# A change to a kernel

A Trainium2 kernel in raw Bass. Each change is traced through the code before it is run; then its result is given, and at the end why.

## The inputs

From the reference program:

~~~python
D_MODEL = 2048
BATCH = 1
SEQ = 256
DEPTH = 1
GRID_W = 64
CTX_LEN = 256
N_MIXERS = 3
N_LAYERS_A = (DEPTH + 2) // N_MIXERS
N_LAYERS_B = (DEPTH + 1) // N_MIXERS
N_LAYERS_C = DEPTH // N_MIXERS
NORM_EPS = 1e-6
ROPE_THETA = 10000.0
SSM_D_INNER = 2 * D_MODEL
SSM_HEAD_DIM = 64
SSM_HEADS = SSM_D_INNER // SSM_HEAD_DIM
SSM_STATE = 128
SSM_GROUPS = 8
SSM_CONV = 3
SSM_CHUNK = 128
SSM_CONV_DIM = SSM_D_INNER + 2 * SSM_GROUPS * SSM_STATE
SSM_IN_DIM = SSM_D_INNER + SSM_CONV_DIM + 2 * SSM_HEADS
HEAD_DIM = 128
WIN_HEADS = D_MODEL // HEAD_DIM
WIN_KV_HEADS = 4
WINDOW = 128
BLOCK = 128
DIFF_HEADS = D_MODEL // (2 * HEAD_DIM)
MOE_GROUPS = 4
MOE_EXPERTS_PER_GROUP = 8
MOE_EXPERTS = MOE_GROUPS * MOE_EXPERTS_PER_GROUP
MOE_TOP_K = 2
MOE_D_FF = D_MODEL // 4
MOE_BLOCK = 128
F32 = jnp.float32
kernel_name = "hybrid_ssd_swa_diffattn_hmoe_dit"
~~~

The reference program's inputs, by name, type and shape:

~~~text
x: float32 [1, 256, 2048]
c: float32 [1, 2048]
ctx: float32 [1, 256, 2048]
c_ctx: float32 [2048]
ada_w: float32 [1, 2048, 12288]
ada_b: float32 [1, 12288]
norm_g: float32 [1, 2, 2048]
ssm_w_in: float32 [1, 2048, 10368]
ssm_conv_w: float32 [1, 3, 6144]
ssm_conv_b: float32 [1, 6144]
ssm_a_log: float32 [1, 2, 64]
ssm_dt_bias: float32 [1, 2, 64]
ssm_d: float32 [1, 64]
ssm_norm_g: float32 [1, 4096]
ssm_w_out: float32 [1, 4096, 2048]
win_w_qkv: float32 [0, 2048, 3072]
win_q_g: float32 [0, 128]
win_k_g: float32 [0, 128]
win_sinks: float32 [0, 16]
win_w_out: float32 [0, 2048, 2048]
diff_w_qkv: float32 [0, 2048, 6144]
diff_q_g: float32 [0, 128]
diff_k_g: float32 [0, 128]
diff_lam: float32 [0, 4, 128]
diff_subln_g: float32 [0, 256]
diff_w_out: float32 [0, 2048, 2048]
moe_w_group: float32 [1, 2048, 4]
moe_b_group: float32 [1, 4]
moe_w_expert: float32 [1, 2048, 32]
moe_b_expert: float32 [1, 32]
moe_w_gate: float32 [1, 32, 2048, 512]
moe_w_up: float32 [1, 32, 2048, 512]
moe_w_down: float32 [1, 32, 512, 2048]
~~~

## The kernel

This version passes the check below. Parts that the changes do not touch are left out, as marked.

~~~python
from contextlib import ExitStack
import numpy as np
import concourse.bass as bass
from concourse import mybir
F32 = mybir.dt.float32
F32R = mybir.dt.float32r
I32 = mybir.dt.int32
U32 = mybir.dt.uint32
ALU = mybir.AluOpType
ACT = mybir.ActivationFunctionType
AX_X = mybir.AxisListType.X
P = 128
EPS = 1e-6
NEG = -1.0e30
CHUNKS = [("B", 0), ("C", 0), ("x", 0), ("z", 0), ("z", 1), ("x", 1), ("z", 2), ("z", 3), ("x", 2), ("x", 3)]
NCH = len(CHUNKS)
CONV_AT = {0: 0, 1: 1, 2: 2, 5: 3, 8: 4, 9: 5}
TURN_AT = {0: 0, 2: 1, 5: 2, 8: 3, 9: 4}
NCONV, NTURN = len(CONV_AT), len(TURN_AT)
TURN_BEFORE = {0: -1, 2: 1, 5: 0, 8: 2, 9: 3}
NADA = 8
ADA_STEP = {0: 0, 1: 1, 2: 2, 3: 3, 5: 4, 6: 5, 7: 6, 8: 7}
LOADS = [("w", 0)] + [t for n in range(NCH - 1) for t in [("w", n + 1)] + ([("a", ADA_STEP[n])] if n in ADA_STEP else [])]
RAW = 3
SLOTS = 64
def build(nc, t):
    D = t["x"].shape[2]
    L = t["x"].shape[1]
    LC = t["ctx"].shape[1]
    T = L + LC
    KC = D // P
    TT = L // P
    DI = t["ssm_norm_g"].shape[1]
    IC = DI // P
    HEADS = t["ssm_d"].shape[1]
    CD = t["ssm_conv_w"].shape[2]
    GN = (CD - DI) // 2
    GROUPS = GN // P
    R = HEADS // GROUPS
    GC = IC // GROUPS
# ... lines 41 to 45 left out
    ADA1 = 2 * KC
    ADA2 = 4 * KC
    NB1 = ADA1 // 4
    assert L == 256 and LC == 256 and R == 8 and GC == 4 and ADA2 == NADA * GROUPS and TT == 2
    FRONT = ADA1 + 1
    FSLOT = [0, 1, 2, 3, 4, 5, 6] * 2 + [7, 8, 3, 4, 5, 6, 7, 8, 3, 4, 5, 6, 7, 8, 4, 6, 7, 8, 4]
    FNTH = [FSLOT[:pos].count(FSLOT[pos]) for pos in range(len(FSLOT))]
    PRE = RAW * FSLOT.count(0)
    assert len(FSLOT) == FRONT and FSLOT.count(0) == FSLOT.count(1) == FSLOT.count(2)
    BLOCK_PAIRS = [(j, NB1 // 2 + j) for j in range(NB1 // 2)]
    A1_ORDER = [blk for pair in BLOCK_PAIRS for blk in pair]
    DT_POS = 4 * NB1 // 2
# ... lines 58 to 63 stand in the diff
    NQ = 4
    NT = 2 * NQ + FC
    WC = 3 * P
    w_in = t["ssm_w_in"][0].rearrange("(k p) n -> p k n", p=P)
# ... lines 68 to 74 stand in the diff
    Z0, X0, B0, C0, DT0 = 0, DI, 2 * DI, 2 * DI + GN, 2 * DI + 2 * GN
    def w_in_at(g, n):
        kind, c = CHUNKS[n]
        return {"z": Z0 + 512 * g + P * c, "x": X0 + 512 * g + P * c, "B": B0 + P * g, "C": C0 + P * g}[kind]
    def conv_col(g, n):
        kind, c = CHUNKS[n]
        return {"x": GC * g + c, "B": IC + g, "C": IC + GROUPS + g}[kind]
    with ExitStack() as ctx:
        def sb(name, shape, dt=F32):
            return ctx.enter_context(nc.sbuf_tensor(name, shape, dt))
        def sem(name):
            return ctx.enter_context(nc.semaphore(name))
        ident = sb("ident", [P, P])
        ones = sb("ones", [P, P])
# ... lines 89 to 93 left out
        adab = packs[:, 0, 0:96]
        g0col, g1col = packs[:, 1, 96:112], packs[:, 1, 112:128]
        ngcol = packs[:, 2, 96:128]
# ... lines 97 to 102 left out
        arow = sb("arow", [P, 512])
# ... lines 104 to 108 left out
        ssq = sb("ssq", [P, 8])
        rms = sb("rms", [P, 8])
        rstd = sb("rstd", [P, 8])
# ... lines 112 to 117 left out
        def at(name, kb, shape, dt=F32):
            size = int(np.prod(shape[1:])) * 4
            assert kb * KB + size <= ARENA, name
            return nc.alloc_sbuf_tensor_at(name, shape, dt, offset=base + int(kb * KB))
        hTh = at("hTh", 0, [P, KC, T], F32R)
        hTl = at("hTl", 32, [P, KC, T], F32R)
        raw = at("raw", 64, [P, RAW, D])
        whi = at("whi", 88, [P, 2, D], F32R)
        wlo = at("wlo", 104, [P, 2, D], F32R)
# ... lines 127 to 132 left out
        zs = at("zs", 164, [P, GC, L])
        dx = at("dx", 168, [P, GC, L])
        st = at("st", 172, [P, 2, 512])
        bT = at("bT", 176, [P, L])
        cT = at("cT", 177, [P, L])
# ... lines 138 to 147 stand in the diff
        prow = at("prow", 184, [P, 3, P])
        sqr0 = at("sqr0", 186, [P, D])
        dtw = at("dtw", 120, [P, 8, T])
# ... lines 151 to 168 stand in the diff
        iota_r = at("iota_r", 194, [P, RPAD])
        strict = at("strict", 193, [P, P])
        iota_e = at("iota_e", 51, [P, NE])
        rt = at("rt", 48, [P, TT, 11, NE])
        pick = at("pick", 186, [P, TT, 3, NE])
# ... lines 174 to 185 stand in the diff
        gsb = at("gsb", 28, [P, FF])
        gTb = at("gTb", 184, [P, L])
# ... lines 188 to 194 left out
        banks = [ctx.enter_context(nc.psum_tensor(f"bank{i}", [P, 512], F32)) for i in range(8)]
        TURN, CBK, STK = banks[3], banks[4], [banks[5], banks[4]]
# ... lines 197 to 203 stand in the diff
        s_x = [sem(f"s_xin{i}") for i in range(2)]
        s_fr = [sem(f"s_fr{i}") for i in range(6)]
        s_const = sem("s_const")
        s_raw = [sem(f"s_raw{i}") for i in range(RAW)]
# ... lines 208 to 210 left out
        s_mean = sem("s_mean")
# ... lines 212 to 217 left out
        s_ada = [sem(f"s_adaq{i}") for i in range(4)]
# ... lines 219 to 222 left out
        s_hi = sem("s_hi")
        s_lo = sem("s_lo")
        s_win = sem("s_win")
        s_wh = sem("s_wh")
        s_drain = sem("s_drain")
        s_cvA = sem("s_cvA")
        s_cvB = sem("s_cvB")
        s_th = sem("s_th")
        s_prod = sem("s_prod")
        s_T = sem("s_T")
        s_Tev = sem("s_Tev")
# ... lines 234 to 255 left out
        s_st = sem("s_st")
        s_stev = sem("s_stev")
# ... lines 258 to 263 stand in the diff
        s_azero = sem("s_azero")
        s_asum = sem("s_asum")
        s_adaev = sem("s_adaev")
        s_ads = sem("s_ads")
        s_yld = [sem(f"s_yld{i}") for i in range(GROUPS)]
# ... lines 269 to 283 stand in the diff
        s_h2 = sem("s_h2")
        s_h2h = sem("s_h2h")
# ... lines 286 to 323 left out
        def a_view(slot):
            return raw[:, slot, :].rearrange("p (k n) -> p k n", k=4)
# ... lines 326 to 333 left out
        def raw_of(pos):
            return pos % RAW
# ... lines 336 to 341 left out
        def _(sp):
            def front_load(pos):
                if pos == DT_POS:
                    src = w_in[:, :, DT0:DT0 + P]
                    dst = front_tile(pos).rearrange("p (k n) -> p k n", k=KC)
                else:
                    a = pos - (pos > DT_POS)
                    src = ada_tile(A1_ORDER[a // 4], a % 4)
                    dst = front_tile(pos).rearrange("p (k n) -> p k n", k=4)
# ... lines 351 to 369 left out
            def slot_free(g, pos, first):
# ... lines 371 to 377 left out
                if kind == "w":
                    sp.wait_ge(s_lo, NCH * bg + (n + 2))
                else:
                    for i in range(4):
                        sp.wait_ge(s_ada[i], NADA * bg + (ADA1 + n + 1))
            def group_loads(g, first=False):
                for pos, (kind, n) in enumerate(LOADS):
# ... lines 385 to 387 left out
                    if kind == "w" and CHUNKS[n] == ("z", 0):
                        src = w_in[:, :, bass.ds(g * 256 + g * 256, P)]
                    elif kind == "w":
                        src = w_in[:, :, bass.ds(w_in_at(g, n), P)]
                    else:
                        src = ada_tile(2 * g + (NB1 + n // 4), n % 4)
                    sp.dma_start(a_view(raw_of(pos)) if kind == "a" else w_view(raw, raw_of(pos)), src).then_inc(s_raw[raw_of(pos)], 16)
            group_loads(0, first=True)
            with sp.Fori(1, GROUPS) as g:
# ... lines 397 to 429 stand in the diff
                             src[e, :, QW * q:QW * q + QW, :].rearrange("o p c n -> (o p) c n")).then_inc(s_wt[j], 16)
# ... lines 431 to 437 stand in the diff
                if j == 6:
# ... lines 439 to 441 left out
                up_gate(slice(0, 1), j)
            sp.wait_ge(s_xg, KC)
            for f in range(FC):
                down(slice(0, 1), f)
# ... lines 446 to 459 left out
            for q in range(4 * TT):
                nb, tt = q % 4, q // 4
                sp.wait_ge(s_acc2, nblk * (4 * TT) + (4 + q + 1))
                sp.dma_start(t["out"][0, tt * P:(tt + 1) * P, nb * 512:nb * 512 + 512], x1[:, tt, nb * 512:nb * 512 + 512]).then_inc(s_out[q % 2], 16)
# ... lines 464 to 466 left out
        def _(pool):
            pool.memset(ident[:, :], 0.0).then_inc(s_const, 1)
            pool.memset(ones[:, :], 1.0).then_inc(s_const, 1)
# ... lines 470 to 476 left out
            pool.affine_select(out=tri_lo[:, :], in_=ones[:, :], compare_op=ALU.is_ge, fill=0.0, base=0,
# ... lines 478 to 480 left out
            for i in range(2):
                rows = slice(HEADS * i, HEADS * (i + 1))
                pool.dma_start(cum_d[rows, :], dtw[rows, 6, 0:L]).then_inc(s_yst[i], 16)
            for i in range(2):
                pool.wait_ge(s_yst[i], 16)
            def load_bc(s, hf):
                for d in range(2):
# ... lines 488 to 524 stand in the diff
                      allow_small_or_imprecise_dtypes=True).then_inc(s_iota, 1)
            pool.affine_select(out=strict[:, :], in_=ones[:, :], compare_op=ALU.is_gt, fill=0.0, base=0,
# ... lines 527 to 529 left out
        def _(act):
# ... lines 531 to 546 left out
            act.activation(cth[:, :, :], cvec[:, :, :], ACT.Tanh).then_inc(s_cvec, 1)
# ... lines 548 to 575 left out
            act.activation(whi[:, 0, :], front_tile(DT_POS), ACT.Copy).then_inc(s_hi, 1)
# ... lines 577 to 580 left out
            def conv_first(g, n):
                width = T if CHUNKS[n][0] in "Bx" else L
                act.wait_ge(s_win, NCH * g + (n + 2))
                if not (isinstance(g, int) and g == 0 and n < 2):
                    act.wait_ge(s_prod, NCH * g + (n - 1))
                col = conv_col(g, n)
                act.activation(cv[:, n % 2, 0:width], banks[(n + 1) % 2][:, 0:width], ACT.Identity,
                               scale=tapc[:, 1, bass.ds(col, 1)], bias=tapc[:, 3, bass.ds(col, 1)]).then_inc(s_cvA, 1)
# ... lines 589 to 591 left out
            act.activation(dtw[:, 1, :], dtw[:, 1, :], ACT.Exp, scale=-1.0).then_inc(s_dexp, 1)
# ... lines 593 to 597 left out
            act.activation(dtw[:, 3, :], dtw[:, 2, :], ACT.Ln).then_inc(s_dln, 1)
# ... lines 599 to 607 stand in the diff
                if n == 0:
                    act.activation(btok[:, :, :], TURN[:, 0:2 * P].rearrange("p (t n) -> p t n", t=2), ACT.Copy).then_inc(s_Tev, 1)
                else:
                    c = CHUNKS[n][1]
                    act.activation(xtok[:, :, P * c:P * c + P], TURN[:, :].rearrange("p (t n) -> p t n", t=4), ACT.Copy).then_inc(s_Tev, 1)
            def decays(s, hf):
# ... lines 614 to 617 left out
                if hf == 1:
                    for h in range(2):
                        act.wait_ge(s_y[h], GC * s + 2)
                act.activation(ce[:, :, :], bc[:, :, :], ACT.Exp).then_inc(s_ebc, 1)
            def steps(g, w, ssd):
                s = g - 1
                for n in range(NCH):
                    if w and n in (4, 9):
                        ada_row(g, n // 9)
                    if w and n + 1 < NCH and not (isinstance(g, int) and g == 0 and n < 2):
                        conv_hi(g, n + 1)
# ... lines 629 to 634 stand in the diff
                        tanh_of(g, n - 1)
                    if n == 0 and ssd:
                        tanh_of(s, NCH - 1)
                    if w and n in CONV_AT:
                        if not (isinstance(g, int) and g == 0 and n == 0):
                            conv_first(g, n)
                    if ssd and n == 0:
                        turn_store(s, 8)
                    if ssd and n == 1:
                        turn_store(s, 9)
                    if ssd and n == 2:
                        act.wait_ge(s_st, s + 1)
                        act.activation(st[:, 0, :], STK[0][:, :], ACT.Copy)
                        act.activation(st[:, 1, :], STK[1][:, :], ACT.Copy).then_inc(s_stev, 1)
                    if w and n in (2, 4, 7):
                        turn_store(g, {2: 0, 4: 2, 7: 5}[n])
            def ada_row(g, j):
                for i in range(4):
                    act.wait_ge(s_ada[i], NADA * g + (ADA1 + 4 * j + 4))
                if not (isinstance(g, int) and g == 0 and j == 0):
                    act.wait_ge(s_asum, 2 * g + j)
                act.activation(arow[:, :], ADAK[:, :], ACT.Copy).then_inc(s_adaev, 1)
            steps(0, True, False)
            with act.Fori(1, GROUPS - 1) as g:
# ... lines 659 to 677 stand in the diff
            act.activation(rms[:, 6:8], ssq[:, 4:6], ACT.Sqrt).then_inc(s_rms, 1)
            for k in range(1, KC, 2):
                act.wait_ge(s_h2t, k + 1)
                act.activation(h2T[:, k, :], banks[k % 2][:, 0:L], ACT.Copy).then_inc(s_h2tA, 1)
            for tt in range(TT):
                act.activation(h2h[:, tt, :], h2[:, tt, :], ACT.Copy).then_inc(s_h2h, 1)
# ... lines 684 to 690 left out
            for k in range(1, KC, 2):
                act.wait_ge(s_xg, k + 1)
                act.activation(xgT[:, k, 0:ROWS], banks[4 + k % 4][:, :], ACT.Copy).then_inc(s_xgA, 1)
            act.wait_ge(s_tab, 1)
            nblk = act.value_load(itab[0:1, 2 * P:2 * P + 1], min_val=2, max_val=P)
            def expert(b):
                for h in range(2):
                    act.wait_ge(s_gu[h], b * NQ + NQ)
                act.activation(gsb[:, :], banks[0][:, :], ACT.Copy).then_inc(s_gc, 1)
# ... lines 700 to 706 left out
        def _(dve):
# ... lines 708 to 757 left out
            def rest(k):
                dve.wait_ge(s_hh, k + 1)
                dve.tensor_tensor(hTl[:, k, :], xnT[:, k, :], hTh[:, k, :].bitcast(F32), ALU.subtract).then_inc(s_hl, 1)
# ... lines 761 to 766 left out
            def lo(m, slot, raw_tile, free=True):
                dve.wait_ge(s_hi, m + 1)
# ... lines 769 to 774 stand in the diff
            ada_rows(2)
# ... lines 776 to 778 left out
            conv_lo(0, 0)
# ... lines 780 to 783 left out
            dve.memset(ADAK[:, :], 0.0).then_inc(s_azero, 1)
            conv_lo(0, 1)
            def store(g, n):
                kind, c = CHUNKS[n]
                dve.wait_ge(s_th, NCH * g + (n + 1))
                if kind == "C":
                    if not (isinstance(g, int) and g == 0):
                        dve.wait_ge(s_cb, g)
                    dst, w = cT[:, :], L
# ... lines 793 to 803 stand in the diff
                    dve.wait_ge(s_prod, NCH * g + (n + 1))
                    dve.tensor_copy(bT[:, :], slx[:, n % 2, 0:L]).then_inc(s_bT, 1)
            def skip_term(g, n):
                c = CHUNKS[n][1]
                dve.wait_ge(s_prod, NCH * g + (n + 1))
                dve.tensor_scalar(dx[:, c, :], slx[:, n % 2, 0:L], dcol[:, bass.ds(GC * g + c, 1)], None, ALU.mult).then_inc(s_dx, 1)
            def differences(s, hf):
                i = 2 * s + (hf + 1)
                dve.wait_ge(s_bc, 32 * i)
                if hf == 1:
                    for h in range(2):
                        dve.wait_ge(s_y[h], GC * s + 2)
# ... lines 816 to 837 left out
            def scaled_x(s):
                dve.wait_ge(s_Tev, NTURN * s + NTURN)
# ... lines 840 to 849 left out
            def finish(s, c):
# ... lines 851 to 860 stand in the diff
                dve.tensor_tensor(cbm[:, 0, 0:P], c0[:, 0:P], tri_up[:, :], ALU.mult)
# ... lines 862 to 866 left out
            def drain(g, n):
                kind = CHUNKS[n][0]
                slot, bank = n % 2, banks[(n + 1) % 2]
                if kind == "z":
                    dve.wait_ge(s_win, NCH * g + (n + 2))
                    dve.tensor_scalar(cv[:, slot, 0:L], bank[:, 0:L], 0.5, None, ALU.mult).then_inc(s_drain, 1)
# ... lines 873 to 882 left out
                dve.scalar_tensor_tensor(o[:, :, 0:L - 1], u[:, :, 1:L], tapc[:, 2, bass.ds(col, 1)], o[:, :, 0:L - 1],
                                         ALU.mult, ALU.add).then_inc(s_drain, 1)
# ... lines 885 to 911 left out
            dve.tensor_tensor(dtw[:, WX, 0:LC], dtw[:, WX, 0:LC], dtw[:, SP_, L:T], ALU.mult).then_inc(s_dec, 1)
# ... lines 913 to 918 left out
            def steps(g, w, ssd):
                s = g - 1
# ... lines 921 to 928 stand in the diff
                        dve.tensor_copy(tokg[:, :, :, :], tokm[:, :, :, bass.ds(R * s, R)]).then_inc(s_tg, 1)
                        dve.wait_ge(s_prod, NCH * s + 2)
# ... lines 931 to 933 left out
                    if ssd and n == 4:
# ... lines 935 to 937 left out
                    if ssd and n == 7:
# ... lines 939 to 961 left out
                    if ssd and n == 1:
                        scaled_x(s)
            def ada_columns(g, j):
                dve.wait_ge(s_asum, 2 * g + (j + 1))
                col = packs[:, 0, bass.ds(GROUPS * g + (ADA1 + 4 * j), 4)]
                dve.tensor_tensor(col, ADAC[:, 8 * j:8 * j + 8:2], col, ALU.add).then_inc(s_ads, 1)
            dve.wait_ge(s_const, 6)
            steps(0, True, False)
            with dve.Fori(1, GROUPS - 1) as g:
# ... lines 971 to 1010 stand in the diff
            dve.reciprocal(rstd[:, 6:8], rms[:, 6:8]).then_inc(s_rstd, 1)
            dve.wait_ge(s_rstd, 3)
            for tt in range(TT):
                dve.scalar_tensor_tensor(h2[:, tt, :], x1[:, tt, :], rstd[:, 6 + tt:7 + tt], scale_b[:, :],
                                         ALU.mult, ALU.mult).then_inc(s_h2a, 1)
                dve.wait_ge(s_h2a, tt + 1)
                dve.tensor_tensor(h2[:, tt, :], h2[:, tt, :], shift_b[:, :], ALU.add).then_inc(s_h2, 1)
# ... lines 1018 to 1118 left out
            def add_rows(b, tt):
                for nb in range(4):
                    cols = slice(512 * nb, 512 * nb + 512)
# ... lines 1122 to 1157 left out
        def _(pe):
# ... lines 1159 to 1240 left out
            def turn(g, n):
                i = NTURN * g + TURN_AT[n]
                pe.wait_ge(s_prod, NCH * g + (n + 1))
                if not (isinstance(g, int) and g == 0 and n == 0):
                    pe.wait_ge(s_Tev, i)
                if n == 0:
                    tiles = [(0, L), (1, L + P)]
                else:
                    tiles = [(q, P * q) for q in range(4)]
                for q, a in tiles:
                    last = pe.transpose(TURN[:, P * q:P * q + P], slx[:, n % 2, a:a + P], ident[:, :])
                last.then_inc(s_T, 1)
# ... lines 1253 to 1282 left out
            def c_times_b(g):
                pe.wait_ge(s_bT, g + 1)
                pe.wait_ge(s_prod, NCH * g + 2)
                if isinstance(g, int) and g == 0:
                    pe.wait_ge(s_tokm, 1)
                else:
                    pe.wait_ge(s_stev, g)
# ... lines 1290 to 1292 left out
            def ada_tile_sum(g, j):
                pos = POS[("a", j)]
                pe.wait_ge(s_raw[raw_of(pos)], raw_count(group_raw(g), pos))
                if j % 4 == 0:
                    if isinstance(g, int) and g == 0 and j == 0:
                        pe.wait_ge(s_azero, 1)
                    else:
                        pe.wait_ge(s_ads, 2 * g + j // 4)
                for i in range(4):
                    pe.matmul(ADAK[32 * i:32 * i + 2, :], cvec[:, 4 * (j % 4) + i, :], a_view(raw_of(pos))[:, i, :],
                              start=(j % 4 == 0), stop=(j % 4 == 3), tile_position=(0, 32 * i)).then_inc(s_ada[i], 1)
            def ada_columns(g, j):
                pe.wait_ge(s_adaev, 2 * g + (j + 1))
# ... lines 1306 to 1314 stand in the diff
                        if isinstance(g, int) and g == 0 and n == 1:
                            pe.wait_ge(s_dtx, 1)
                        else:
                            pe.wait_ge(s_drain, NCH * g + (n - 1))
# ... lines 1319 to 1325 stand in the diff
                    if w and n in (2, 4, 7):
                        turn(g, {2: 0, 4: 2, 7: 5}[n])
                    if ssd and n in (3, 6):
# ... lines 1329 to 1336 left out
            steps(0, True, False)
            with pe.Fori(1, GROUPS - 1) as g:
# ... lines 1339 to 1368 stand in the diff
                    pe.wait_ge(s_h2tV if k % 2 == 0 else s_h2tA, k // 2)
                for tt in range(TT):
                    last = pe.transpose(banks[k % 2][:, P * tt:P * tt + P], h2[:, tt, P * k:P * k + P], ident[:, :])
# ... lines 1372 to 1467 left out
    shape = _np.shape(inputs["x"])
# ... lines 1469 to 1472 left out
~~~

## The check

Each version is built for the chip and then run in the instruction-level simulator with its race detector on. The run must end, and the outputs must be finite and agree with the reference within bounds. A version can fail by a data race, a semaphore race, a deadlock, NaN or inf, wrong values, a read of memory that it has not written, or a refusal by the build. The simulator fills memory that was never written with NaN and refuses most reads of bytes that still belong to an earlier tile. The race detector takes semaphore waits and drains, with what follows from them, as order. Queue order serves between TensorE's matmuls and transposes, except in the row-tile case below; on another engine it does not order a compute instruction's write after an earlier compute instruction's read, whatever the distance. It also counts as data races, when nothing orders them, two engines on one PSUM bank and 32-partition quadrant, reads included; two matmuls from different row tiles of one tiling mode into one bank and quadrant; and two Pool instructions in which different Q7 cores both read or both write the same 16 partitions, the cores being counted from each operand's start partition. A wait on an engine's compute instruction covers its earlier compute instructions. Most reads of SBUF or PSUM bytes last written under another tensor's name are refused, padding included.

## Change 1, to the kernel above

~~~diff
--- before.py
+++ after.py
@@ -58,6 +58,11 @@
     SMALL = 9
     assert PRE % RAW == 0 and len(LOADS) % RAW == 0
     OUT0 = PRE + len(LOADS) * GROUPS
+    OTILES = [(nb, q) for nb in range(2) for q in range(GROUPS - 1)] + [(0, GROUPS - 1), (1, GROUPS - 1)]
+    OTILES += [(nb, q) for nb in range(2, 4) for q in range(GROUPS)]
+    NOT = len(OTILES)
+    OLAST = {nb: max(i for i, x in enumerate(OTILES) if x[0] == nb) for nb in range(4)}
+    M_END = 1 + NCH * GROUPS + NOT
     M_OUT = 1 + NCH * GROUPS
     HALF = R // 2
     QW = KC // 4
@@ -68,7 +73,7 @@
     ada_w = t["ada_w"][0].rearrange("(k p) n -> p k n", p=P)
     def ada_tile(blk, q):
         return ada_w[:, 4 * q:4 * q + 4, bass.ds(512 * blk, 512)]
-    w_out = t["ssm_w_out"][0].rearrange("(k p) n -> k p n", p=P)
+    w_out = t["ssm_w_out"][0].rearrange("(k p) n -> p k n", p=P)
     w_gate = t["moe_w_gate"][0].rearrange("e (p c) n -> e p c n", c=KC)
     w_up = t["moe_w_up"][0].rearrange("e (p c) n -> e p c n", c=KC)
     w_down = t["moe_w_down"][0].rearrange("e (f p) n -> e p f n", p=P)
@@ -138,10 +143,12 @@
         cT2 = at("cT2", 178, [P, L])
         btok = at("btok", 179, [P, TT, P])
         cv = at("cv", 180, [P, 2, T])
-        th = at("th", 184, [P, 2, T])
+        th = at("th", 184, [P, 2, L])
+        yhb = at("yhb", 186, [P, 2, L], F32R)
         slx = at("slx", 188, [P, 2, T])
         cbm = at("cbm", 192, [P, 2, WC])
         ybuf = at("ybuf", 195, [P, 2, L])
+        ylb = at("ylb", 195, [P, 2, L], F32R)
         xrows = at("xrows", 120, [P, 4, D])
         fr = [at(f"fr{i}", kb, [P, D]) for i, kb in enumerate((16, 24, 48, 56, 136, 144))]
         xnT = at("xnT", 152, [P, KC, T])
@@ -151,18 +158,17 @@
         a1rows = at("a1rows", 186, [P, 2, 512])
         cpad = at("cpad", 194, [P, KC, 32])
         drow = at("drow", 196, [P, HEADS])
-        yraw = at("yraw", 0, [P, IC, L])
-        yh = at("yh", 32, [P, IC, L], F32R)
-        yl = at("yl", 120, [P, IC, L], F32R)
+        yh = at("yh", 0, [P, IC, L], F32R)
+        yl = at("yl", 32, [P, IC, L], F32R)
         ysq = at("ysq", 152, [P, 2, L])
-        a2row = at("a2row", 154, [ADA2, P])
-        a2c = at("a2c", 156, [P, ADA2])
+        a2c = arow[:, 0:ADA2]
+        a2row = arow[0:ADA2, P:2 * P]
         gate_b = at("gate_b", 164, [P, D])
         scale_b = at("scale_b", 172, [P, D])
         shift_b = at("shift_b", 180, [P, D])
-        x1 = at("x1", 0, [P, TT, D])
-        h2 = at("h2", 16, [P, TT, D])
-        sqr1 = at("sqr1", 120, [P, D])
+        x1 = at("x1", 136, [P, TT, D])
+        h2 = at("h2", 120, [P, TT, D])
+        sqr1 = at("sqr1", 52, [P, D])
         h2T = at("h2T", 32, [P, KC, L])
         rw = at("rw", 188, [P, KC, NG + NE])
         rbias = at("rbias", 190.5, [P, NG + NE])
@@ -174,12 +180,12 @@
         rs = at("rs", 184, [P, 12, NE])
         ridx = at("ridx", 187, [P, TT, 2, 8], U32)
         onehot = at("onehot", 32, [P, TT, ROWS], F32R)
-        h2h = at("h2h", 120, [P, TT, D], F32R)
-        h2l = at("h2l", 136, [P, TT, D], F32R)
+        h2h = at("h2h", 0, [P, TT, D], F32R)
+        h2l = at("h2l", 16, [P, TT, D], F32R)
         tokdiag = at("tokdiag", 36, [P, TT, 4, P])
         tokrow = at("tokrow", 40, [P, 4, L])
         xgT = at("xgT", 52, [P, KC, RPAD])
-        wt = [at(f"wt{j}", kb, [P, D]) for j, kb in enumerate((88, 96, 104, 112, 152, 160, 168, 176, 120, 128, 136, 144))]
+        wt = [at(f"wt{j}", kb, [P, D]) for j, kb in enumerate((88, 96, 104, 112, 152, 160, 168, 176, 120, 128, 0, 8))]
         osb = at("osb", 16, [P, 2, 512])
         gate5_h = at("gate5_h", 24, [P, 2, 512])
         xe = at("xe", 44, [P, KC, SLOTS])
@@ -197,7 +203,8 @@
         ADAK = banks[2]
         ADAC = banks[2][:, 0:16]
         cum_d = nc.dram_tensor("cum_d", (P, L), F32, kind="Internal").ap()
-        y_d = nc.dram_tensor("y_d", (DI, L), F32, kind="Internal").ap()
+        yh_d = nc.dram_tensor("yh_d", (DI, L), F32R, kind="Internal").ap()
+        yl_d = nc.dram_tensor("yl_d", (DI, L), F32R, kind="Internal").ap()
         mod_d = nc.dram_tensor("mod_d", (ADA2, P), F32, kind="Internal").ap()
         s_pack = sem("s_pack")
         s_small = sem("s_small")
@@ -258,6 +265,8 @@
         s_y = [sem(f"s_y{h}") for h in range(2)]
         s_fin1 = sem("s_fin1")
         s_fin2 = sem("s_fin2")
+        s_fin3 = sem("s_fin3")
+        s_yout = sem("s_yout")
         s_yst = [sem(f"s_yst{i}") for i in range(2)]
         s_a1e = sem("s_a1e")
         s_a1T = sem("s_a1T")
@@ -269,15 +278,13 @@
         s_ysq = sem("s_ysq")
         s_yss = sem("s_yss")
         s_yt = sem("s_yt")
-        s_yh = sem("s_yh")
-        s_yl = sem("s_yl")
+        s_ysum = sem("s_ysum")
         s_a2 = sem("s_a2")
         s_a2T = sem("s_a2T")
         s_a2r = sem("s_a2r")
         s_mod = sem("s_mod")
         s_modb = sem("s_modb")
         s_xres = sem("s_xres")
-        s_wo = sem("s_wo")
         s_x1a = sem("s_x1a")
         s_x1 = sem("s_x1")
         s_h2a = sem("s_h2a")
@@ -397,33 +404,32 @@
                 group_loads(g)
             def y_load(g):
                 for i in range(2):
-                    sp.wait_ge(s_yst[i], 16 * 2 * (g + 1) + 16)
-                sp.dma_start(yraw[:, GC * g:GC * g + GC, :],
-                             y_d[512 * g:512 * g + 512, :].rearrange("(c p) t -> p c t", p=P)).then_inc(s_yld[g], 16)
-            sp.wait_ge(s_win, M_OUT)
-            for g in range(GROUPS - 1):
-                y_load(g)
-            for k in range(IC):
-                if k < RAW:
-                    bk, bn = LOADS[len(LOADS) - RAW + k]
+                    sp.wait_ge(s_yst[i], 16 * 4 * (g + 1) + 16)
+                for src, dst in ((yh_d, yh), (yl_d, yl)):
+                    sp.dma_start(dst[:, GC * g:GC * g + GC, :],
+                                 src[512 * g:512 * g + 512, :].rearrange("(c p) t -> p c t", p=P)).then_inc(s_yld[g], 16)
+            for i, (nb, q) in enumerate(OTILES):
+                if i < RAW:
+                    bk, bn = LOADS[len(LOADS) - RAW + i]
                     if bk == "w":
                         sp.wait_ge(s_lo, NCH * (GROUPS - 1) + bn + 2)
                     else:
-                        for i in range(4):
-                            sp.wait_ge(s_ada[i], NADA * (GROUPS - 1) + ADA1 + bn + 1)
+                        for c in range(4):
+                            sp.wait_ge(s_ada[c], NADA * (GROUPS - 1) + ADA1 + bn + 1)
                 else:
-                    sp.wait_ge(s_lo, M_OUT + k - RAW + 1)
-                sp.dma_start(raw[:, (OUT0 + k) % RAW, :], w_out[k]).then_inc(s_raw[(OUT0 + k) % RAW], 16)
-                if k == 2:
+                    sp.wait_ge(s_lo, M_OUT + i - RAW + 1)
+                sp.dma_start(a_view(raw_of(OUT0 + i)), w_out[:, 4 * q:4 * q + 4, 512 * nb:512 * nb + 512]).then_inc(s_raw[raw_of(OUT0 + i)], 16)
+                if i == RAW - 1:
+                    sp.wait_ge(s_win, M_OUT)
+                    for g in range(GROUPS - 1):
+                        y_load(g)
+                if i == OLAST[0] - 1:
                     y_load(GROUPS - 1)
-                    sp.wait_ge(s_fin2, IC)
+                    sp.dma_start(x1[:, :, :], t["x"][0].rearrange("(t p) d -> p t d", p=P)).then_inc(s_xres, 16)
                     sp.dma_start(rw[:, :, 0:NG], t["moe_w_group"][0].rearrange("(k p) n -> p k n", p=P)).then_inc(s_rwl, 16)
                     sp.dma_start(rw[:, :, NG:NG + NE], t["moe_w_expert"][0].rearrange("(k p) n -> p k n", p=P)).then_inc(s_rwl, 16)
                     sp.dma_start(rbias[:, 0:NG], t["moe_b_group"][0].partition_broadcast(P)).then_inc(s_rwl, 16)
                     sp.dma_start(rbias[:, NG:NG + NE], t["moe_b_expert"][0].partition_broadcast(P)).then_inc(s_rwl, 16)
-            sp.wait_ge(s_yl, IC)
-            sp.wait_ge(s_yss, IC)
-            sp.dma_start(x1[:, :, :], t["x"][0].rearrange("(t p) d -> p t d", p=P)).then_inc(s_xres, 16)
             def up_gate(e, j):
                 src, q = (w_gate, w_up)[j % 2], j // 2
                 sp.dma_start(wt[j][:, :].rearrange("p (c n) -> p c n", c=QW),
@@ -431,7 +437,7 @@
             def down(e, f):
                 sp.dma_start(wt[2 * NQ + f][:, :], w_down[e, :, f:f + 1, :].rearrange("o p f n -> (o p) (f n)")
                              ).then_inc(s_wt[2 * NQ + f], 16)
-            sp.wait_ge(s_wo, IC)
+            sp.wait_ge(s_win, M_END)
             for j in range(2 * NQ):
                 if j == 4:
                     sp.wait_ge(s_x1, 4 * TT)
@@ -488,37 +494,46 @@
                     src = cum_d[bass.ds(R * s + (d * HEADS + HALF * hf), HALF), :].rearrange("a b -> (a b)").partition_broadcast(P)
                     dst = bc[:, d * HALF:(d + 1) * HALF, :].rearrange("p a b -> p (a b)")
                     pool.dma_start(dst, src).then_inc(s_bc, 16)
-            def group_io(s):
+            def bc_other_half(s):
                 pool.wait_ge(s_seg, 2 * s + 1)
                 pool.wait_ge(s_ebc, 2 * s + 1)
                 load_bc(s, 1)
+            def y_stores(s):
                 for c in range(GC):
-                    pool.wait_ge(s_fin2, GC * s + c + 1)
-                    pool.dma_start(y_d[bass.ds(512 * s + P * c, P), :], ybuf[:, c % 2, :]).then_inc(s_yst[c % 2], 16)
+                    pool.wait_ge(s_yout, GC * s + c + 1)
+                    pool.dma_start(yh_d[bass.ds(512 * s + P * c, P), :], yhb[:, c % 2, :]).then_inc(s_yst[c % 2], 16)
+                    pool.dma_start(yl_d[bass.ds(512 * s + P * c, P), :], ylb[:, c % 2, :]).then_inc(s_yst[c % 2], 16)
             load_bc(0, 0)
             with pool.Fori(0, GROUPS - 1) as s:
-                group_io(s)
+                bc_other_half(s)
+                y_stores(s)
                 pool.wait_ge(s_seg, 2 * s + 2)
                 pool.wait_ge(s_ebc, 2 * s + 2)
                 load_bc(s + 1, 0)
-            group_io(GROUPS - 1)
+            bc_other_half(GROUPS - 1)
             pool.wait_ge(s_a2r, 1)
             pool.dma_start(mod_d[:, :], a2row[:, :]).then_inc(s_mod, 16)
+            y_stores(GROUPS - 1)
             pool.wait_ge(s_mod, 16)
-            pool.wait_ge(s_fin2, IC)
+            for i in range(2):
+                pool.wait_ge(s_yst[i], 16 * 4 * GROUPS + 16)
             for i, dst in enumerate((gate_b, shift_b, scale_b)):
                 pool.dma_start(dst[:, :], mod_d[KC * i:KC * i + KC, :].rearrange("a b -> (a b)").partition_broadcast(P)).then_inc(s_modb, 16)
             for k in range(IC):
                 if k % GC == 0:
-                    pool.wait_ge(s_yld[k // GC], 16)
+                    pool.wait_ge(s_yld[k // GC], 32)
+                if k > 0:
+                    pool.wait_ge(s_yss, k)
+                yk = ysq[:, 1 if k == 0 else 0, :]
+                pool.tensor_tensor(yk, yh[:, k, :].bitcast(F32), yl[:, k, :].bitcast(F32), ALU.add).then_inc(s_ysum, 1)
+                pool.wait_ge(s_ysum, k + 1)
                 if k == 0:
-                    pool.tensor_tensor(ysq[:, 1, :], yraw[:, 0, :], yraw[:, 0, :], ALU.mult).then_inc(s_yss, 1)
+                    pool.tensor_tensor(yk, yk, yk, ALU.mult).then_inc(s_yss, 1)
                     continue
-                pool.wait_ge(s_yss, k)
-                pool.tensor_tensor(ysq[:, 0, :], yraw[:, k, :], yraw[:, k, :], ALU.mult).then_inc(s_ysq, 1)
+                pool.tensor_tensor(yk, yk, yk, ALU.mult).then_inc(s_ysq, 1)
                 pool.wait_ge(s_ysq, k)
                 pool.tensor_tensor(ysq[:, 1, :], ysq[:, 1, :], ysq[:, 0, :], ALU.add).then_inc(s_yss, 1)
-            pool.wait_ge(s_wo, IC)
+            pool.wait_ge(s_win, M_END)
             pool.iota(iota_r[:, :], pattern=[[1, RPAD]], base=0, channel_multiplier=0,
                       allow_small_or_imprecise_dtypes=True).then_inc(s_iota, 1)
             pool.iota(iota_e[:, :], pattern=[[1, NE]], base=0, channel_multiplier=0,
@@ -599,9 +614,22 @@
             act.wait_ge(s_cumr, 1)
             act.activation(dtw[:, 7, 0:LC], dtw[:, 6, L:T], ACT.Exp, scale=-1.0, bias=tot[:, 0:1]).then_inc(s_dw, 1)
             def tanh_of(g, n):
-                w = T if CHUNKS[n][0] in "Bx" else L
                 act.wait_ge(s_drain, NCH * g + (n + 1))
-                act.activation(th[:, n % 2, 0:w], cv[:, n % 2, 0:w], ACT.Tanh).then_inc(s_th, 1)
+                if CHUNKS[n][0] in "Bx":
+                    if not (isinstance(g, int) and (g == 0 and TURN_BEFORE[n] <= 0)):
+                        act.wait_ge(s_T, NTURN * g + TURN_BEFORE[n])
+                    act.activation(slx[:, n % 2, :], cv[:, n % 2, :], ACT.Tanh).then_inc(s_th, 1)
+                else:
+                    act.activation(th[:, n % 2, :], cv[:, n % 2, 0:L], ACT.Tanh).then_inc(s_th, 1)
+            def out_hi(i):
+                nb, q = OTILES[i]
+                m = M_OUT + i
+                act.wait_ge(s_raw[raw_of(OUT0 + i)], 16 * ((OUT0 + i) // RAW + 1))
+                act.wait_ge(s_wh, m - 1)
+                for j in range(4):
+                    last = act.activation(whi[:, m % 2, 512 * j:512 * j + 512], raw[:, raw_of(OUT0 + i), 512 * j:512 * j + 512], ACT.Copy,
+                                          scale=ngcol[:, 4 * q + j:4 * q + j + 1])
+                last.then_inc(s_hi, 1)
             def turn_store(g, n):
                 i = TURN_AT[n]
                 act.wait_ge(s_T, NTURN * g + (i + 1))
@@ -629,6 +657,10 @@
                     if w and n + 1 == NCH:
                         if not (isinstance(g, int) and g == GROUPS - 1):
                             conv_hi(g + 1, 0)
+                        else:
+                            out_hi(0)
+                    if not w:
+                        out_hi(n + 1)
                     if ssd and n in (0, 4):
                         decays(s, n // 4)
                     if n > 0 and w:
@@ -659,19 +691,12 @@
                 steps(g, True, True)
             steps(GROUPS - 1, True, True)
             steps(GROUPS, False, True)
-            for k in range(IC):
-                if k % GC == 0:
-                    act.wait_ge(s_yld[k // GC], 16)
-                act.activation(yh[:, k, :], yraw[:, k, :], ACT.Copy, scale=ngcol[:, k:k + 1]).then_inc(s_yh, 1)
-                m = M_OUT + k
-                act.wait_ge(s_raw[(OUT0 + k) % RAW], 16 * ((OUT0 + k) // RAW + 1))
-                if k >= 2:
-                    act.wait_ge(s_wo, k - 1)
-                act.activation(whi[:, m % 2, :], raw[:, (OUT0 + k) % RAW, :], ACT.Copy).then_inc(s_hi, 1)
+            for i in range(NCH + 1, NOT):
+                out_hi(i)
             act.wait_ge(s_mean, 2)
             act.activation(rms[:, 4:6], ssq[:, 0:2], ACT.Sqrt).then_inc(s_rms, 1)
             for tt in range(TT):
-                act.wait_ge(s_x1, 4 * (tt + 1))
+                act.wait_ge(s_x1, 7 + tt)
                 act.wait_ge(s_ssq, 4 + tt)
                 act.activation(sqr1[:, :], x1[:, tt, :], ACT.Square, accum_out=ssq[:, 2 + tt:3 + tt]).then_inc(s_ssq, 1)
             act.wait_ge(s_mean, 3)
@@ -769,6 +794,16 @@
                 if free:
                     dve.wait_ge(s_win, m - 1)
                 dve.tensor_tensor(wlo[:, slot, :], raw_tile, whi[:, slot, :].bitcast(F32), ALU.subtract).then_inc(s_lo, 1)
+            def out_lo(i):
+                nb, q = OTILES[i]
+                m = M_OUT + i
+                dve.wait_ge(s_hi, m + 1)
+                dve.wait_ge(s_win, m - 1)
+                for j in range(4):
+                    cols = slice(512 * j, 512 * j + 512)
+                    last = dve.scalar_tensor_tensor(wlo[:, m % 2, cols], raw[:, raw_of(OUT0 + i), cols], ngcol[:, 4 * q + j:4 * q + j + 1],
+                                                    whi[:, m % 2, cols].bitcast(F32), ALU.mult, ALU.subtract)
+                last.then_inc(s_lo, 1)
             def conv_lo(g, n):
                 lo(NCH * g + (n + 1), (n + 1) % 2, raw[:, raw_of(POS[("w", n)]), :],
                    free=not (isinstance(g, int) and g == 0 and n == 0))
@@ -793,11 +828,9 @@
                 elif kind == "z":
                     dst, w = zs[:, c, :], L
                 else:
-                    i = NTURN * g + TURN_BEFORE[n]
-                    if not (isinstance(g, int) and (g == 0 and TURN_BEFORE[n] <= 0)):
-                        dve.wait_ge(s_T, i)
                     dst, w = slx[:, n % 2, :], T
-                dve.scalar_tensor_tensor(dst, th[:, n % 2, 0:w], 1.0, cv[:, n % 2, 0:w], ALU.add, ALU.mult).then_inc(s_prod, 1)
+                src = dst if kind in "Bx" else th[:, n % 2, :]
+                dve.scalar_tensor_tensor(dst, src, 1.0, cv[:, n % 2, 0:w], ALU.add, ALU.mult).then_inc(s_prod, 1)
                 if kind == "B":
                     if not (isinstance(g, int) and g == 0):
                         dve.wait_ge(s_cb, g)
@@ -851,10 +884,14 @@
                 for h in range(2):
                     dve.wait_ge(s_y[h], GC * s + (c + 1))
                 dve.wait_ge(s_dx, GC * s + (c + 1))
-                dve.wait_ge(s_yst[c % 2], 32 * s + (16 * (c // 2) + 16))
+                dve.wait_ge(s_yst[c % 2], 64 * s + (32 * (c // 2) + 16))
                 dve.tensor_tensor(ybuf[:, c % 2, :], banks[6 + c % 2][:, 0:L], dx[:, c, :], ALU.add).then_inc(s_fin1, 1)
                 dve.wait_ge(s_fin1, GC * s + (c + 1))
                 dve.tensor_tensor(ybuf[:, c % 2, :], ybuf[:, c % 2, :], zs[:, c, :], ALU.mult).then_inc(s_fin2, 1)
+                dve.wait_ge(s_fin2, GC * s + (c + 1))
+                dve.tensor_copy(yhb[:, c % 2, :], ybuf[:, c % 2, :]).then_inc(s_fin3, 1)
+                dve.wait_ge(s_fin3, GC * s + (c + 1))
+                dve.tensor_tensor(ylb[:, c % 2, :], ybuf[:, c % 2, :], yhb[:, c % 2, :].bitcast(F32), ALU.subtract).then_inc(s_yout, 1)
             def masked(g):
                 dve.wait_ge(s_cb, g + 1)
                 c0, c1 = CBK[:, 0:L], CBK[:, L:2 * L]
@@ -921,8 +958,21 @@
                 for n in range(NCH):
                     if w and n + 1 < NCH and not (isinstance(g, int) and g == 0 and n < 2):
                         conv_lo(g, n + 1)
-                    if w and n + 1 == NCH and not (isinstance(g, int) and g == GROUPS - 1):
-                        conv_lo(g + 1, 0)
+                    if w and n + 1 == NCH:
+                        if not (isinstance(g, int) and g == GROUPS - 1):
+                            conv_lo(g + 1, 0)
+                        else:
+                            out_lo(0)
+                    if not w:
+                        out_lo(n + 1)
+                    if not w and n == 1:
+                        dve.wait_ge(s_ads, 2 * GROUPS)
+                        dve.tensor_copy(a2c, adab[:, ADA1:ADA1 + ADA2]).then_inc(s_a2, 1)
+                        dve.wait_ge(s_a2, 1)
+                        dve.scalar_tensor_tensor(a2c[:, 2 * KC:3 * KC], a2c[:, 2 * KC:3 * KC], 1.0, g1col, ALU.add, ALU.mult).then_inc(s_a2, 1)
+                    if not w and n == 3:
+                        dve.wait_ge(s_a2T, 1)
+                        dve.tensor_copy(a2row, ADAK[0:ADA2, 0:P]).then_inc(s_a2r, 1)
                     if w and n == 5:
                         ada_columns(g, 0)
                     if ssd and n == 0:
@@ -971,40 +1021,36 @@
                 steps(g, True, True)
             steps(GROUPS - 1, True, True)
             steps(GROUPS, False, True)
-            dve.wait_ge(s_ads, 2 * GROUPS)
-            dve.tensor_copy(a2c[:, :], adab[:, ADA1:ADA1 + ADA2]).then_inc(s_a2, 1)
-            dve.wait_ge(s_a2, 1)
-            dve.scalar_tensor_tensor(a2c[:, 2 * KC:3 * KC], a2c[:, 2 * KC:3 * KC], 1.0, g1col, ALU.add, ALU.mult).then_inc(s_a2, 1)
-            dve.wait_ge(s_a2T, 1)
-            dve.tensor_copy(a2row[:, :], banks[3][0:ADA2, 0:P]).then_inc(s_a2r, 1)
-            for k in range(IC):
-                dve.wait_ge(s_yh, k + 1)
-                dve.scalar_tensor_tensor(yl[:, k, :], yraw[:, k, :], ngcol[:, k:k + 1], yh[:, k, :].bitcast(F32),
-                                         ALU.mult, ALU.subtract).then_inc(s_yl, 1)
-                m = M_OUT + k
-                dve.wait_ge(s_hi, m + 1)
-                if k >= 2:
-                    dve.wait_ge(s_wo, k - 1)
-                dve.tensor_tensor(wlo[:, m % 2, :], raw[:, (OUT0 + k) % RAW, :], whi[:, m % 2, :].bitcast(F32),
-                                  ALU.subtract).then_inc(s_lo, 1)
-            dve.wait_ge(s_wo, IC)
-            dve.wait_ge(s_modb, 48)
-            dve.wait_ge(s_yss, IC)
-            for q in range(8):
-                tt, nb = q // 4, slice(q % 4 * 512, q % 4 * 512 + 512)
-                dve.tensor_tensor(h2[:, tt, nb], banks[q][:, :], gate_b[:, nb], ALU.mult).then_inc(s_x1a, 1)
-                if q == 3:
-                    dve.wait_ge(s_yt, 1)
-                    dve.tensor_scalar(ssq[:, 0:2], banks[0][:, 0:2], 1.0 / DI, EPS, ALU.mult, ALU.add).then_inc(s_mean, 1)
+            def leave(nb):
+                dve.wait_ge(s_win, M_OUT + OLAST[nb] + 1)
+                for tt in range(TT):
+                    dve.tensor_tensor(h2[:, tt, 512 * nb:512 * nb + 512], banks[2 * nb + tt][:, :], gate_b[:, 512 * nb:512 * nb + 512],
+                                      ALU.mult).then_inc(s_x1a, 1)
+            def residual(nb, tt):
+                cols = slice(512 * nb, 512 * nb + 512)
+                dve.scalar_tensor_tensor(x1[:, tt, cols], h2[:, tt, cols], rstd[:, 4 + tt:5 + tt], x1[:, tt, cols],
+                                         ALU.mult, ALU.add).then_inc(s_x1, 1)
+            for i in range(NCH + 1, NOT):
+                out_lo(i)
+                if i == OLAST[0] + 2:
+                    dve.wait_ge(s_modb, 48)
+                for nb in range(3):
+                    if i == OLAST[nb] + 2:
+                        leave(nb)
+            dve.wait_ge(s_yt, 1)
+            dve.tensor_scalar(ssq[:, 0:2], banks[0][:, 0:2], 1.0 / DI, EPS, ALU.mult, ALU.add).then_inc(s_mean, 1)
             dve.wait_ge(s_rms, 2)
             dve.reciprocal(rstd[:, 4:6], rms[:, 4:6]).then_inc(s_rstd, 1)
             dve.wait_ge(s_rstd, 2)
+            dve.wait_ge(s_x1a, 6)
+            dve.wait_ge(s_xres, 16)
+            for tt in range(TT):
+                for nb in range(3):
+                    residual(nb, tt)
+            leave(3)
             dve.wait_ge(s_x1a, 8)
-            dve.wait_ge(s_xres, 16)
-            for q in range(8):
-                tt, nb = q // 4, slice(q % 4 * 512, q % 4 * 512 + 512)
-                dve.scalar_tensor_tensor(x1[:, tt, nb], h2[:, tt, nb], rstd[:, 4 + tt:5 + tt], x1[:, tt, nb],
-                                         ALU.mult, ALU.add).then_inc(s_x1, 1)
+            for tt in range(TT):
+                residual(3, tt)
             dve.wait_ge(s_ssq, 6)
             dve.tensor_scalar(ssq[:, 4:6], ssq[:, 2:4], 1.0 / D, EPS, ALU.mult, ALU.add).then_inc(s_mean, 1)
             dve.wait_ge(s_rms, 3)
@@ -1306,9 +1352,35 @@
                 for i in range(4):
                     last = pe.matmul(ADAC[:, 8 * j + 2 * i:8 * j + 2 * i + 2], arow[:, P * i:P * i + P], sel[:, :], start=True, stop=True)
                 last.then_inc(s_asum, 1)
+            def out_tile(i):
+                nb, q = OTILES[i]
+                m = M_OUT + i
+                if q == 0:
+                    pe.wait_ge((s_drain, s_a2r, s_stev, s_fin1)[nb], (NCH * GROUPS, 1, GROUPS, IC)[nb])
+                if q == 0 and nb == 1:
+                    pe.wait_ge(s_Tev, NTURN * GROUPS)
+                pe.wait_ge(s_yld[q], 32)
+                pe.wait_ge(s_hi, m + 1)
+                for a, ring in ((yh, whi), (yl, whi), (yh, wlo)):
+                    if ring is wlo:
+                        last.then_inc(s_wh, 1)
+                        pe.wait_ge(s_lo, m + 1)
+                    for j in range(4):
+                        for tt in range(TT):
+                            last = pe.matmul(banks[2 * nb + tt][:, :], a[:, 4 * q + j, P * tt:P * tt + P], ring[:, m % 2, 512 * j:512 * j + 512],
+                                             start=(q == 0 and j == 0 and a is yh and ring is whi),
+                                             stop=(q == GROUPS - 1 and j == 3 and ring is wlo))
+                last.then_inc(s_win, 1)
             def steps(g, w, ssd):
                 s = g - 1
                 for n in range(NCH):
+                    if not w and n == 0:
+                        turn(s, 8)
+                    if not w:
+                        out_tile(n)
+                    if not w and n == 2:
+                        pe.wait_ge(s_a2, 2)
+                        pe.transpose(ADAK[0:ADA2, 0:P], a2c, ident[:, :]).then_inc(s_a2T, 1)
                     if w and not (isinstance(g, int) and g == 0 and n == 0):
                         m = NCH * g + (n + 1)
                         pe.wait_ge(s_hi, m + 1)
@@ -1319,7 +1391,7 @@
                         project(banks[(n + 1) % 2], (n + 1) % 2, T if CHUNKS[n][0] in "Bx" else L, s_win, m)
                         if isinstance(g, int) and g == 0 and n == 2:
                             dt_turn()
-                    if ssd and n in (0, 1):
+                    if ssd and (n == 1 or (n == 0 and w)):
                         turn(s, (8, 9)[n])
                     if ssd and n == 2:
                         states(s)
@@ -1339,30 +1411,14 @@
                 steps(g, True, True)
             steps(GROUPS - 1, True, True)
             steps(GROUPS, False, True)
-            pe.wait_ge(s_Tev, NTURN * GROUPS)
-            pe.wait_ge(s_a2, 2)
-            pe.transpose(banks[3][0:ADA2, 0:P], a2c[:, :], ident[:, :]).then_inc(s_a2T, 1)
-            pe.wait_ge(s_stev, GROUPS)
-            pe.wait_ge(s_a2r, 1)
-            pe.wait_ge(s_fin1, IC)
-            for k in range(IC):
-                m = M_OUT + k
-                for ys_, seen, ring in ((yh, s_yh, whi), (yl, s_yl, whi), (yh, s_lo, wlo)):
-                    if ring is wlo:
-                        pe.wait_ge(s_lo, m + 1)
-                    else:
-                        pe.wait_ge(seen, k + 1)
-                        pe.wait_ge(s_hi, m + 1)
+            for i in range(NCH, NOT):
+                out_tile(i)
+                if i == NOT - 3:
+                    pe.wait_ge(s_yss, IC)
+                    pe.wait_ge(s_x1a, 2)
                     for tt in range(TT):
-                        for nb in range(4):
-                            last = pe.matmul(banks[4 * tt + nb][:, :], ys_[:, k, P * tt:P * tt + P], ring[:, m % 2, 512 * nb:512 * nb + 512],
-                                             start=(k == 0 and ys_ is yh and ring is whi), stop=(k == IC - 1 and ring is wlo))
-                last.then_inc(s_wo, 1)
-            pe.wait_ge(s_yss, IC)
-            pe.wait_ge(s_x1a, 1)
-            for tt in range(TT):
-                last = pe.matmul(banks[0][:, tt:tt + 1], ysq[:, 1, P * tt:P * tt + P], ones[:, 0:1], start=True, stop=True)
-            last.then_inc(s_yt, 1)
+                        last = pe.matmul(banks[0][:, tt:tt + 1], ysq[:, 1, P * tt:P * tt + P], ones[:, 0:1], start=True, stop=True)
+                    last.then_inc(s_yt, 1)
             pe.wait_ge(s_h2, TT)
             for k in range(KC):
                 if k >= 2:
~~~

### Trace

1. Hunks in order.
- Constants: `OTILES`, `NOT`=32, `OLAST`, `M_END`. Trips: nb 0 q 0..6 (i=0..6), nb 1 q 0..6 (7..13), (0,7)=14, (1,7)=15, nb 2 = 16..23, nb 3 = 24..31. `OLAST`={14,15,23,31}, `M_OUT`=81, `M_END`=113.
- `w_out` view: the printed lines are identical.
- `th` narrowed, `yhb` at 186, `ylb` over `ybuf` at 195.
- `yh` to 0, `yl` to 32; `a2c`/`a2row` inside `arow`; `x1`, `h2`, `sqr1`, `h2h`, `h2l` and two `wt` slots moved.
- DRAM `yh_d`, `yl_d`; semaphores `s_fin3`, `s_yout`, `s_ysum` added; `s_yh`, `s_yl`, `s_wo` dropped.
- SP: output weights load as `OTILES` into `raw`; y and x1 loads move.
- Pool: two stores per chunk, sum of hi and lo before squaring.
- ACT: tanh of B/x goes to `slx`; `out_hi` writes `whi`.
- DVE: `out_lo` writes `wlo`; `finish` splits y; `leave`/`residual`; a2 work moves into the last steps.
- PE: `out_tile` on banks 2nb+tt; a2 transpose in `ADAK`; statistics after i=29.

2. Space. `yh` is 32*256*4 = 32 KiB: 0..32, and `yl` 32..64, the bytes of `hTh` and `hTl`. `sp.wait_ge(s_win, M_OUT)` (81) stands before `y_load`, and 81 projections were counted (m=0..80). The old reads are over.

3. Do the y stores count right? Each (s,c) adds 2*16 on `s_yst[c%2]`, so 64 per group after the initial 16. `finish` waits 64s+32(c//2)+16: for s=0, c=0, 16; c=2, 48; s=7, c=3, 496. `y_load(g)` waits 64(g+1)+16, for g=7, 528, the full total. Both stores of a chunk are covered by each sum. `ylb` is written over `ybuf` element for element after `s_fin3`; the next `finish` of that slot rewrites `ybuf` after the stores. This part is ordered.

4. In-place SiLU for B/x: ACT writes `slx` after `s_T` at the old turn's count, and the DVE reads it after `s_th`, giving `s_prod`. The slot's other readers, `tensor_copy(bT...)` and `skip_term`, are DVE instructions of the slot's earlier tile. `s_drain` for tile n is a later DVE instruction if the unseen loop order is as the names suggest; part of that loop is left out.

5. `arow` reuse: `dve.wait_ge(s_ads, 2 * GROUPS)` needs 16, each after an `s_asum` from the PE reads of `arow`. The ACT write precedes those through `s_adaev`. The transpose waits `s_a2` at 2, and `a2row` is written after `s_a2T`. Bank 2 is then given to nb=1 at i=7 with `s_a2r` at 1; bank 3 with `s_Tev` at 40. Banks 0/1 wait `s_drain` 80, banks 4/5 `s_stev` 8, banks 6/7 `s_fin1` 32. Each new accumulation has `start` only at q=0, j=0, and the bank is its own, so no has_written bits of another group are cleared.

6. Tail banks. `leave(0)` waits `s_win` 96 (tile i=14 complete), `leave(1)` 97, `leave(2)` 105, `leave(3)` 113. The sums into bank 0 after i=29 wait `s_x1a` 2, both reads of banks 0 and 1. `sqr1` at 52..60 lies over `yl`, but ACT waits `s_x1` 7, which follows `leave(3)`. Gate, shift and scale (164..188) cover `yhb` too; Pool waits `s_yst` 528 first. These places close.

7. Is there a circular wait? SP waits for all y stores between loads 13 and 14; DVE needs only out_lo(10) inside its last steps, whose load is already issued. Pool waits `s_a2r`, set at DVE n=3. PE tile 7 needs the same. No cycle appears in the printed lines.

8. The `raw` ring: load i waits `s_lo` at 81+i-3+1, which is the lo part of tile i-3, same slot. Its ACT reader came before, since out_lo waits `s_hi`. Closed for `raw`.

9. The `whi` ring has two slots and two readers: PE, and DVE in
`dve.scalar_tensor_tensor(wlo..., whi[:, m % 2, cols].bitcast(F32), ...)`. ACT overwrites a slot with tile m after `act.wait_ge(s_wh, m - 1)`. In `out_tile`, `s_wh` is raised on the last (yl, whi) matmul, before `pe.wait_ge(s_lo, m + 1)`. With one increment per tile from m=0, m-1 means tile m-2's hi matmuls are over. What orders the write after DVE's lo(m-2)?

10. The `s_raw` wait carries only lo(m-3) by step 8. In the group loop the interleaved "a" loads made it stronger: w4 is at position 7 and SP had passed the wait for position 4, hence w2's lo at position 3; w6 at 10 passed 7, w4; w9 at 16 passed 13, w7 at 12. There lo(m-2) was always implied. `OTILES` has no "a" loads, so this cover vanishes. The removed ACT wait `act.wait_ge(s_wo, k - 1)` had covered it too, because the whole tile includes its wlo matmuls.

11. Early trips: out_hi(2) comes after `tanh_of(s, NCH - 1)`, whose `s_drain` 80 comes after out_lo(0) if that drain is in the last step, as it appears. out_hi(4) follows `s_st`, hence the DVE's `scaled_x` after out_lo(2). Other waits cover these two.

12. Middle and tail trips: take i=19, m=100, slot 0, previous user i=17 (m=98). ACT has no other wait in `for i in range(NCH + 1, NOT)`. Load 19 needs `s_lo` 98, lo(16). PE tile 17 hi part needs `s_hi` 99 and tile 16 complete, so lo(16) again. After out_lo(16) the DVE stands at `dve.wait_ge(s_modb, 48)` and runs `leave(0)` before out_lo(17). ACT can therefore write `whi[:, 0]` with tile 19 before or during the DVE's read for tile 17. Nothing printed orders the pair. The same hole repeats at i=18..31.

13. Could the count of `s_wh` close it? `project` is left out. If the dt projection did not raise `s_wh`, m-1 would mean tile m-1's hi part, and PE order would imply lo(m-2). The slot-free form m-1 matches `dve.wait_ge(s_win, m - 1)`, where the dt projection is counted, and `project` is handed m in the common way. That reading stays the likelier one; the line itself is unseen.

14. Weighing: y splitting, bank handover, `arow` and the tail all close. The open place is ACT's `whi` write against DVE's read two tiles back: `s_wh` orders only PE, `s_raw` only tile m-3. Since the detector goes by order and not by timing, a data race on SBUF is forecast; wrong values would be second to it.

Verdict before the run: it fails with a data race (chance of passing: 17 in 100).

### Result

The version was refused by the build.

~~~text
ValueError: only gpsimd can initiate dmas that cast (dtypes that differ, or float32r to float32r), but attempted to cast in_=AP(tensor=DRamTensorHandle(name='yh_d', shape=VecI64([4096, 256]), dtype=dt.float32r, base_partition=0, manual_sbuf_range=None, manual_base_name=None, donated_from=None), offset=0, ap=[[256, 128], [32768, 4], [1, 256]], const_val=None, runtime_checks=(), dep_tracking_offset=None) to out=AP(tensor=SBTensorHandle(name='yh_88', shape=VecI64([128, 32, 256]), dtype=dt.float32r, base_partition=0, manual_sbuf_range=(27456, 60224), manual_base_name='yh', donated_from=None), offset=0, ap=[[8192, 128], [256, 4], [1, 256]], const_val=None, runtime_checks=(), dep_tracking_offset=None)
  line 1526, in kernel: build(nc, t)
  line 348, in build: @block.sync
  line 425, in _: y_load(g)
  line 409, in y_load: sp.dma_start(dst[:, GC * g:GC * g + GC, :],
~~~

## Trying a fix

The message names `sp.dma_start` in `y_load`, with `yh_d` and `yh` both float32r. The build counts float32r to float32r as a cast and admits it from gpsimd only. The change made `yh_d`, `yl_d`, `yh` and `yl` F32R but left their loads on SP, so the `yl` pass has the same slip; the Pool stores use the permitted engine. One repair is to issue both loads from Pool. That keeps the output F32R for the matmuls. Groups 0 to 6 fit before the last `bc_other_half`, group 7 after its stores. SP keeps the 528 wait before it loads `x1`. The message says nothing of `whi`, but steps 9 to 12 show its gap, so `out_hi` also waits for `s_lo` at m-1.

~~~diff
--- before.py
+++ after.py
@@ -403,10 +403,4 @@
             with sp.Fori(1, GROUPS) as g:
                 group_loads(g)
-            def y_load(g):
-                for i in range(2):
-                    sp.wait_ge(s_yst[i], 16 * 4 * (g + 1) + 16)
-                for src, dst in ((yh_d, yh), (yl_d, yl)):
-                    sp.dma_start(dst[:, GC * g:GC * g + GC, :],
-                                 src[512 * g:512 * g + 512, :].rearrange("(c p) t -> p c t", p=P)).then_inc(s_yld[g], 16)
             for i, (nb, q) in enumerate(OTILES):
                 if i < RAW:
@@ -420,10 +414,7 @@
                     sp.wait_ge(s_lo, M_OUT + i - RAW + 1)
                 sp.dma_start(a_view(raw_of(OUT0 + i)), w_out[:, 4 * q:4 * q + 4, 512 * nb:512 * nb + 512]).then_inc(s_raw[raw_of(OUT0 + i)], 16)
-                if i == RAW - 1:
-                    sp.wait_ge(s_win, M_OUT)
-                    for g in range(GROUPS - 1):
-                        y_load(g)
                 if i == OLAST[0] - 1:
-                    y_load(GROUPS - 1)
+                    for c in range(2):
+                        sp.wait_ge(s_yst[c], 16 * 4 * GROUPS + 16)
                     sp.dma_start(x1[:, :, :], t["x"][0].rearrange("(t p) d -> p t d", p=P)).then_inc(s_xres, 16)
                     sp.dma_start(rw[:, :, 0:NG], t["moe_w_group"][0].rearrange("(k p) n -> p k n", p=P)).then_inc(s_rwl, 16)
@@ -504,4 +495,10 @@
                     pool.dma_start(yh_d[bass.ds(512 * s + P * c, P), :], yhb[:, c % 2, :]).then_inc(s_yst[c % 2], 16)
                     pool.dma_start(yl_d[bass.ds(512 * s + P * c, P), :], ylb[:, c % 2, :]).then_inc(s_yst[c % 2], 16)
+            def y_load(g):
+                for i in range(2):
+                    pool.wait_ge(s_yst[i], 16 * 4 * (g + 1) + 16)
+                for src, dst in ((yh_d, yh), (yl_d, yl)):
+                    pool.dma_start(dst[:, GC * g:GC * g + GC, :],
+                                   src[512 * g:512 * g + 512, :].rearrange("(c p) t -> p c t", p=P)).then_inc(s_yld[g], 16)
             load_bc(0, 0)
             with pool.Fori(0, GROUPS - 1) as s:
@@ -511,4 +508,7 @@
                 pool.wait_ge(s_ebc, 2 * s + 2)
                 load_bc(s + 1, 0)
+            pool.wait_ge(s_win, M_OUT)
+            for g in range(GROUPS - 1):
+                y_load(g)
             bc_other_half(GROUPS - 1)
             pool.wait_ge(s_a2r, 1)
@@ -518,4 +518,5 @@
             for i in range(2):
                 pool.wait_ge(s_yst[i], 16 * 4 * GROUPS + 16)
+            y_load(GROUPS - 1)
             for i, dst in enumerate((gate_b, shift_b, scale_b)):
                 pool.dma_start(dst[:, :], mod_d[KC * i:KC * i + KC, :].rearrange("a b -> (a b)").partition_broadcast(P)).then_inc(s_modb, 16)
@@ -625,4 +626,5 @@
                 nb, q = OTILES[i]
                 m = M_OUT + i
+                act.wait_ge(s_lo, m - 1)
                 act.wait_ge(s_raw[raw_of(OUT0 + i)], 16 * ((OUT0 + i) // RAW + 1))
                 act.wait_ge(s_wh, m - 1)
~~~

All float32r DMAs printed now start on Pool, and every `s_yld` count stays 32. Projection 80 needs only group 6's Pool work, already issued, so the wait for `s_win` 81 makes no cycle. `s_lo` at m-1 orders the `whi` write after the DVE's read two tiles back. Remaining risks are left-out readers of reused SBUF, the build's view of the bitcast and F32R tiles, and a wait in an unseen line; passing is somewhat likelier than not. Chance of passing: 60 in 100.

The patched version failed with a data race.

~~~text
RaceCondition: Single-core race (core 0)
WRITE(sqr1_96) without proper synchronization with prior op WRITE(xgT_112) which is Pool instruction #229, but this WRITE is only synchronized with Pool instructions through #225.
Prior Instruction I-1126 :  PL Memset out=[dt.float32@xgT_112_set+512:[[9216, 128], [576, 16], [1, 64]]] mode=Const constant=0  update:S[s_iota]++1
Current Instruction I-1954 : ACT Activation wait:S[s_ssq]>=4 out=[dt.float32@sqr1_96_set:[[2048, 128], [1, 2048]], dt.float32@ssq_set+2:[[8, 128], [1, 1]]] in=[dt.float32@x1_94_set:[[4096, 128], [1, 2048]], 0, 1, 0] func=ActivationFunctionType.Square  update:S[s_ssq]++1
~~~

### A second try, on top of the first

The run shows the first fault gone and another, which it hid, now showing. The Pool memset writes `xgT` with a 576-byte step and an offset of 512 bytes: the last 64 bytes of each 144-column row. `xgT` covers 52 to 88 KiB, and the change moved `sqr1` from 120 to 52, so the ACT Square scratch covers 52 to 60, some of those pads included. Pool is synchronised through #225 only, while the memset is #229; ACT waits for `s_ssq` and `s_x1`, which say nothing of it, and the Square could overwrite the pads. `sqr1` needs bytes without such a writer. At 0 its forerunner `yh` is finished: PE took `s_yss` 32 before tile 30, and `s_x1` 7 follows `s_win` 113. Its successor `h2h` comes after `s_mean` 3, hence `s_ssq` 6. A wait alone would leave the pads overwritten.

~~~diff
--- before.py
+++ after.py
@@ -169,5 +169,5 @@
         x1 = at("x1", 136, [P, TT, D])
         h2 = at("h2", 120, [P, TT, D])
-        sqr1 = at("sqr1", 52, [P, D])
+        sqr1 = at("sqr1", 0, [P, D])
         h2T = at("h2T", 32, [P, KC, L])
         rw = at("rw", 188, [P, KC, NG + NE])
~~~

The 8 KiB scratch now ends below `h2l` at 16 and lies away from `xgT`. Bytes 0 to 16 held `x1` before the change until the output, so a left-out late tile there is unlikely. No count changes. The rest of the tail has not run yet: `h2l` now stays at 16 to 32 until the gather, where `osb`, `gate5_h` and `gsb` lie, and an early write of one of these in left-out lines could race. Passing is likelier than not. Chance of passing: 72 in 100.

The patched version passed the check.

The run confirms the moves to Pool and to 0; the `s_lo` wait was not tested alone, nor the version on a chip. This cures both faults, giving up y loads issued by SP. The first try says that the change made `yh` and `yl` F32R, but both were F32R before it; the change made `yh_d` and `yl_d` F32R and let a DMA write `yh` and `yl`. In the last cause, "576-byte step", "512 bytes", "64 bytes" and "144-column row" are wrong: these are float32 elements, 64 of 576 columns. "A wait alone" fails on ACT; by the printed lines Pool's memset waiting for `s_ssq` 6 would serve, though this was not run.

## Why change 1 failed

The Trainium skill's DMA page gives the rule: a float32r source is read as float32, so a float32r destination always casts, and casting is for SWDGE only. Before the change `yraw` and `y_d` were both `F32`, and `act.activation` made `yh`. The values in `yhb` and `ylb` are already float32r when they leave.

The second fault's rule is that a scratch tile needs order against every other writer of its bytes, even when nobody reads the scratch. The `s_win` wait at `M_END` lets Pool's tail and the DVE's `leave(3)` start together, and nothing orders the two after it. At 120 `sqr1` lay clear of `xgT`.

On a chip. The build refuses this version, so no program exists and nothing reaches a chip.

The trace in hindsight. No step tested the DMA operands. Step 1 listed "DRAM `yh_d`, `yl_d`" without their dtype, step 2 took only the size of `yh`, and step 3 counted the stores. Step 1 is also false on the `w_out` view: the printed lines differ, `k p n` before and `p k n` after, which the new load's indexing needs.

Step 6 closed `sqr1` against `yl` alone, so its "These places close" is false, and so is step 14 where it says that the tail closes. The printed `at("xgT", 52, [P, KC, RPAD])` shares its bytes; the memset stands in left-out lines, so only the overlap could be seen beforehand.

Steps 9 to 12 named a third fault: ACT rewriting `whi` while the DVE may still read it for tile m-2. No run shows it, since the build stopped first and the patched version has `act.wait_ge(s_lo, m - 1)`, which covers that read. The race is likely real, though not run.

Step 12 gave its range as i=18..31, which is too narrow. At i=13, load 13 needs `s_lo` 92, which is lo(10), and `s_wh` 93 implies no more than that, while lo(11) is the read at risk. The counts in steps 3 and 8 stand on recount.

To carry over. When a change makes a DRAM tensor or a DMA's destination float32r, check the dtype on both sides of each `dma_start` and its issuing engine before tracing semaphores: a float32r destination casts, and only gpsimd may issue it. When it moves a tile, list every tile on the new bytes, later ones and their fills included.
